# A change to a kernel

A Trainium2 kernel in raw Bass. Each change is traced through the code before it is run; then its result is given, and at the end why.

## The inputs

From the reference program:

~~~python
D_MODEL = 1024
BATCH = 1
SEQ = 512
DEPTH = 1
DEC_BATCH = 8
DEC_SEQ = 8
PAST_LEN = 2048
PAGE_SIZE = 128
N_HEADS = 8
HEAD_DIM = 128
HD_ATT = N_HEADS * HEAD_DIM
ATT_SCALE = HEAD_DIM ** -0.5
N_IDX_HEADS = 8
IDX_DIM = 64
IDX_SCALE = IDX_DIM ** -0.5 * N_IDX_HEADS ** -0.5
TOPK_MAX = 256
Q_BLOCK = 32
N_BUCKETS = 32
MAX_DISTANCE = 128
CHUNK = 128
SG_GROUPS = 8
SG_GROUP_DIM = 128
D_SG = SG_GROUPS * SG_GROUP_DIM
D_FF = 2816
CONV_W = 3
EPS = 1e-6
IN_SPLIT_SIZES = (HD_ATT, HD_ATT, HD_ATT, N_IDX_HEADS * IDX_DIM, N_IDX_HEADS, IDX_DIM, D_SG, D_SG, D_MODEL, D_MODEL)
W_IN_COLS = sum(IN_SPLIT_SIZES)
kernel_name = 'hybrid_dsa_gmlp_convffn_step'
_drawn_inputs = setup_inputs
def setup_inputs(seed: int = 0) -> dict:
    key = jax.random.key(seed)
    ks = jax.random.split(key, 24)
    f32 = jnp.float32
    n_pages = PAST_LEN // PAGE_SIZE
    n_used = DEC_BATCH * n_pages
    n_phys = n_used + n_used // 4
    def nrm(k, shape, scale=1.0):
        return jax.random.normal(k, shape, f32) * scale
    page_table = jax.random.permutation(ks[6], n_phys)[:n_used].reshape(DEC_BATCH, n_pages).astype(jnp.int32)
    return {
        'x_prompt': nrm(ks[0], (BATCH, SEQ, D_MODEL)),
        'x_sample': nrm(ks[1], (DEC_BATCH, DEC_SEQ, D_MODEL)),
        'cache_k': nrm(ks[2], (DEPTH, n_phys, PAGE_SIZE, N_HEADS, HEAD_DIM)),
        'cache_v': nrm(ks[3], (DEPTH, n_phys, PAGE_SIZE, N_HEADS, HEAD_DIM)),
        'cache_idx_k': nrm(ks[4], (DEPTH, n_phys, PAGE_SIZE, IDX_DIM)),
        'state_ffn_conv': nrm(ks[5], (DEPTH, DEC_BATCH, CONV_W - 1, 2 * D_FF)),
        'page_table': page_table,
        'rel_bias': nrm(ks[7], (N_BUCKETS, N_HEADS), 0.5),
        'norm_mix_g': 1.0 + nrm(ks[8], (DEPTH, D_MODEL), 0.05),
        'w_in': nrm(ks[9], (DEPTH, D_MODEL, W_IN_COLS), D_MODEL ** -0.5),
        'sg_norm_g': 1.0 + nrm(ks[10], (DEPTH, D_SG), 0.05),
        'sg_w_s': nrm(ks[11], (DEPTH, SG_GROUPS, CHUNK, CHUNK), CHUNK ** -0.5),
        'sg_b': 1.0 + nrm(ks[12], (DEPTH, SG_GROUPS, CHUNK), 0.05),
        'w_branch_a': nrm(ks[13], (DEPTH, HD_ATT, D_MODEL), HD_ATT ** -0.5),
        'w_branch_b': nrm(ks[14], (DEPTH, D_SG, D_MODEL), D_SG ** -0.5),
        'w_out': nrm(ks[15], (DEPTH, D_MODEL, D_MODEL), D_MODEL ** -0.5),
        'norm_ffn_g': 1.0 + nrm(ks[16], (DEPTH, D_MODEL), 0.05),
        'w_up': nrm(ks[17], (DEPTH, D_MODEL, 2 * D_FF), D_MODEL ** -0.5),
        'ffn_conv_w': nrm(ks[18], (DEPTH, CONV_W, 2 * D_FF), CONV_W ** -0.5),
        'ffn_conv_b': nrm(ks[19], (DEPTH, 2 * D_FF), 0.01),
        'w_down': nrm(ks[20], (DEPTH, D_FF, D_MODEL), D_FF ** -0.5),
        'norm_final_g': 1.0 + nrm(ks[21], (D_MODEL,), 0.05),
    }
def setup_inputs(seed=0):
    import zlib
    import numpy as np
    out = dict(_drawn_inputs(seed))
    spreads = {}
    factors = {'sg_b': 3.138, 'ffn_conv_b': 8.0}
    for name, (base, spread) in spreads.items():
        noise = np.random.default_rng([zlib.crc32(name.encode()), seed]).standard_normal(out[name].shape)
        drawn = base * np.exp(spread * noise) if base else spread * noise
        out[name] = jnp.asarray(drawn.astype(out[name].dtype))
    for name, factor in factors.items():
        out[name] = (out[name] * factor).astype(out[name].dtype)
    return out
~~~

## The kernel

This version passes the check below. Parts that the changes do not touch are left out, as marked.

~~~python
import math
from contextlib import ExitStack
import numpy as np
import concourse.bass as bass
from concourse import mybir
F32 = mybir.dt.float32
F32R = mybir.dt.float32r
I32 = mybir.dt.int32
ALU = mybir.AluOpType
ACT = mybir.ActivationFunctionType
AX_X = mybir.AxisListType.X
P = 128
D = 1024
KT = D // P
TP = 512
NB_, NS = 8, 8
TS = NB_ * NS
T = TP + TS
HALF = T // 2
R = 5
H, HD = 8, 128
IDX = 64
PAGE, NPAGES = 128, 16
PAST = PAGE * NPAGES
NKEY = PAST + NS
NPG = NPAGES + 1
NCOL = NPG * PAGE
FF = 2816
FB = FF // P
TOPK_P, TOPK_S = 128, 256
EPS = 1e-6
ATT_SCALE = HD ** -0.5
IDX_SCALE = IDX ** -0.5 * 8 ** -0.5
NEG = -float(2 ** 120)
MARK = -3.4028234663852886e38
ARENA = 16512
BIASW = 384
COL = dict(q=0, k=1024, v=2048, iq=3072, iw=3584, ik=3592, su=3656, sv=4680, ga=5704, gb=6728)
SP_OFF = [0, 128, 384, 768]
SP_COLS = 1280
_CONST = [('ident', 128), ('newcausal', 8), ('newblock', 64), ('caus', 128), ('bd', 64), ('rep', 64),
          ('swap', 128), ('dup', 128), ('selp', 512), ('selT', 256), ('hmask', 8), ('bucket', BIASW)]
KEPT = 6
# ... lines 44 to 47 left out
NCONST = _at
NKEPT = sum(w for _, w in _CONST[:KEPT])
def shape_constants():
    c = np.zeros((P, NCONST), np.float32)
    def put(name, a):
        o, w = COFF[name]
        a = np.asarray(a, np.float32).reshape(a.shape[0], -1)
        c[:a.shape[0], o:o + w] = a
# ... lines 56 to 73 left out
    put('newcausal', np.where(t[None, :] <= np.tile(t, NB_)[:, None], 0.0, NEG))
# ... lines 75 to 79 left out
    put('rep', (t[:, None] == np.tile(t, NB_)[None, :]).astype(np.float32))
# ... lines 81 to 87 left out
def hybrid_kernel(nc, x_prompt, x_sample, cache_k, cache_v, cache_idx_k, state_ffn_conv, page_table, rel_bias,
# ... lines 89 to 93 left out
    bias_scr = nc.dram_tensor("bias_scratch", (P, H, BIASW), F32, kind="Internal").ap()
    mask_scr = nc.dram_tensor("mask_scratch", (TS, NCOL), F32, kind="Internal").ap()
    sv_scr = nc.dram_tensor("sv_scratch", (R, P, D), F32, kind="Internal").ap()
    side_scr = {k: nc.dram_tensor(f"{k}_scratch", (P, KT, T), F32, kind="Internal").ap() for k in ('ga', 'gb', 'su')}
    x_scr = [nc.dram_tensor(f"x_scratch{i}", (P, KT, T), F32, kind="Internal").ap() for i in range(2)]
    class Singles:
        def __init__(self, banks):
            self.banks, self.fills, self.slots = banks, 0, {}
        def add(self, *name):
            self.slots[name] = (self.fills, self.fills % self.banks, self.fills // self.banks)
            self.fills += 1
    class Pairs:
        def __init__(self):
            self.uses, self.at, self.slots = [0, 0], 0, {}
        def add(self, *name, at=None):
            at = self.at if at is None else at
            self.slots[name] = (at, self.uses[at])
            self.uses[at] += 1
            self.at = 1 - at
# ... lines 113 to 115 left out
    SIDE_B = [(1, 1), (1, 1), (1, 1), (1, 1), (1, 2), (1, 2), (1, 2), (1, 2)]
    SIDE_K = [2, 5, 8, 11, 14]
    SIDE_V = [{8: 1}, {8: 1}, {8: 1}, {8: 1}, {8: 1}, {8: 1}, {8: 1}, {}]
    side_at, todo = {}, list(side)
    def put_side(place, n):
        side_at[place] = [todo.pop(0) for _ in range(n)]
# ... lines 122 to 125 left out
    for G in range(2):
        for kp in SIDE_K:
# ... lines 128 to 188 left out
    for G in range(2):
        for kp in range(NPG):
# ... lines 191 to 215 left out
    for kind in ('wb', 'out'):
# ... lines 217 to 234 left out
    NW, NH = 3, 2
    chunks, slot_value, chunk_list = {}, [0] * NW, []
    def add_chunk(name, loads, last_tile):
        n = len(chunk_list)
        slot_value[n % NW] += 16 * loads
        chunks[name] = (n, slot_value[n % NW])
        chunk_list.append((name, last_tile))
# ... lines 242 to 255 left out
    DOWN = [(0, 0), (1, 0), (0, 1), (1, 1)] + [(c, kh) for c in range(2, 8) for kh in range(2)]
# ... lines 257 to 259 left out
    with ctx:
        def at(name, off, words, dt=F32, rows=P):
            return nc.alloc_sbuf_tensor_at(name, [rows, words], dt, offset=ARENA + 4 * off)
        def blocks(a, n):
            return a.rearrange("p (n c) -> p n c", n=n)
        BLK = KT * T
# ... lines 266 to 280 left out
        ST = at("ST", o_st, 120)
        VT = at("VT", o_vt, 200)
        ones = at("ones", o_ones, P)
        PTAB = at("PTAB", o_ptab, NB_ * NPAGES, I32, 1)
        CST = at("CST", o_cst, NCONST)
        NBr = blocks(at("NBr", o_nbr, 272)[:, :], 2)
        W = [at(f"W{i}", o_w + 2048 * i, 2048) for i in range(NW)]
        WL = [at(f"WL{i}", o_w + 2048 * i, 2048, F32R) for i in range(NW)]
        WH = [at(f"WH{i}", o_wh + 2048 * i, 2048, F32R) for i in range(NH)]
        R1 = at("R1", o_r1, 9728)
        R2 = at("R2", o_r2, 4608)
        SR = at("SR", o_sr, NCOL)
        R3 = at("R3", o_r3, 7424)
        RB = at("RB", o_rb, 2048)
        IKWT = blocks(at("IKWT", o_ikw, 360)[:, :], 5)
        IWS = blocks(at("IWS", o_ikw + 360, 40)[:, :], 5)
        class Act:
            def __init__(self, name, hi, lo, n=KT):
                self.whole = blocks(at(name, lo, n * T)[:, :], n)
                self.hi = blocks(at(name + "_hi", hi, n * T, F32R)[:, :], n)
                self.lo = blocks(at(name + "_lo", lo, n * T, F32R)[:, :], n)
            def hi_block(self, k):
                return self.hi[:, k, :]
            def lo_block(self, k):
                return self.lo[:, k, :]
            def whole_block(self, k):
                return self.whole[:, k, :]
# ... lines 308 to 312 left out
        GAT = blocks(at("GAT", o_xl, BLK)[:, :], KT)
        GBT = blocks(at("GBT", o_xh, BLK)[:, :], KT)
# ... lines 315 to 317 left out
        SQ = [blocks(at(f"SQ{i}", o, BLK)[:, :], KT) for i, o in enumerate((o_xh, o_r1, o_x))]
        YN = SQ[2]
        xT = [xT0, xT1, xT2]
        oaT, obT, mT = oa.whole, ob.whole, mg.whole
        NG = 18
        GA = [[at(f"G{i}{s}", o, 2 * T * n, d) for i, (o, n) in enumerate(((o_r1, NG), (o_xh, FB - NG)))]
              for s, d in (("", F32), ("_hilo", F32R))]
        o_conv = o_r1 + 2 * T * NG
        CV = at("CV", o_conv, 4752)
        RSF = at("RSF", o_conv + 4752, T)
        STH = at("STH", o_tmp, 1496)
        STG = at("STG", o_tmp, 2 * T)
        stage = [STG[:, T * i:T * i + T] for i in range(2)]
        def gated(f, part):
            g, i = (0, f) if f < NG else (1, f - NG)
            return GA[1][g][:, 2 * T * i + T * part:2 * T * i + T * part + T]
        def gated_whole(f):
            g, i = (0, f) if f < NG else (1, f - NG)
            return GA[0][g][:, 2 * T * i + T:2 * T * i + 2 * T]
        def const(name, rows=P):
            o, w = COFF[name]
            return CST[0:rows, o:o + w]
        ident = const('ident')
        XL = blocks(R1[:, 0:5120], 5)
        BV = blocks(R1[:, 5120:8192], H)
        RBB = blocks(R1[0:32, 8192:9216], H)
        VR = blocks(R1[:, 9216:9472], 2)
        RBT = R1[0:32, 9472:9480]
        iqT = blocks(R2[:, 0:2304], 4)
        IKW = R2[:, 2304:2880]
        IKPAD = blocks(R2[:, 2880:3904], 2)
        MS = R3[:, 0:SP_COLS]
        IQB = blocks(R3[:, 1280:1792], 4)
        IQSW = blocks(R3[:, 1792:2048], 4)
        IKN = [R3[:, 2048 + 512 * i:2560 + 512 * i].rearrange("p (j a d) -> p j a d", j=4, a=2) for i in range(4)]
        IKT = [R3[:, 4096 + 512 * i:4608 + 512 * i] for i in range(2)]
        RL = [R3[:, 5120 + 512 * i:5632 + 512 * i] for i in range(2)]
        RL2 = [R3[:, 6144 + 512 * i:6656 + 512 * i] for i in range(2)]
        SWM = blocks(R3[:, 7168:7424], 4)
        IKNEW = blocks(ST[:, 0:32], 4)
        RLN = ST[:, 32:64]
        TMP32 = blocks(ST[:, 64:96], 4)
        IWC = ST[:, 96:100]
# ... lines 361 to 363 left out
        RS = [SR[:, 0:T], RSF[:, :], RSF[:, :]]
        S = SR[0:TS, :]
        BT = blocks(RB[:, 0:2048], H)
        qT = blocks(R2[:, :], H)
        V = blocks(R1[:, 0:4096], 4)
        kT = blocks(R1[:, 4096:8704], H)
        Vn = R1[:, 8704:9728]
        MB = R3[:, 1280:2560]
        L = [R3[:, 2560 + 1280 * i:3840 + 1280 * i] for i in range(2)]
        PT = blocks(R3[:, 5120:7168], 4)
        KO = [R3[:, 5120 + 1024 * i:6144 + 1024 * i] for i in range(2)]
        ring = [R1[:, 1024 * i:1024 * i + 1024] for i in range(8)]
        LS = blocks(R2[:, 0:2 * NCOL], 2)
        OS = [blocks(R2[:, 256 * i:256 * i + 256], 2) for i in range(2)]
        MG = SR
        QN = blocks(R1[:, 8192:8704], H)
        NBd = [R2[:, 4352:4608], at("NBd1", o_ikw, 256)[:, :]]
        PTs = R3[:, 0:2 * NCOL].rearrange("p (g k c) -> p g k c", g=2, k=NPG)
        QB = R3[:, 4352:6400].rearrange("p (g h j c) -> p g h j c", g=2, h=H, j=4)
        kTn = blocks(R3[:, 6400:7424], H)
        KR = [blocks(R1[:, 4096 * i:4096 * i + 4096], 4) for i in range(2)]
        KTB = [a.rearrange("p (n k r) -> p n k r", n=16, r=4) for a in (RB[:, 0:2048], R3[:, 0:2048], R3[:, 2048:4096])]
        SV = blocks(R1[:, 4608:9728], 5)
        SG = R3[:, 0:1024]
        SB = blocks(R3[:, 1024:2048], 8)
        WS = blocks(R3[:, 2048:3072], 8)
        WT = blocks(R3[:, 3072:4096], 8)
        BD = blocks(R3[0:TS, 4096:4608], 8)
        TMPS = [SR[:, 576 * i:576 * i + 576] for i in range(2)]
        JUNK = SR[:, 1152:2176]
        HPb = [[CV[:, 594 * (2 * i + k):594 * (2 * i + k) + 594] for k in range(2)] for i in range(2)]
        CB = [[CV[:, 2376 + 592 * (2 * i + k):2968 + 592 * (2 * i + k)] for k in range(2)] for i in range(2)]
        SRAW = blocks(R1[:, 5760:6528], 6)
        STT_ = STH[:, 0:704]
        HCP = STH[:, 704:792]
        HCS = STH[:, 792:1496]
        CO = blocks(RB[:, 0:896], 7)
        YO = blocks(R1[:, 0:1024 * R], R)
        MX = [ST[:, 24 + 16 * i:28 + 16 * i] for i in range(2)]
        NM = [ST[:, 28 + 16 * i:32 + 16 * i] for i in range(2)]
        SU = [ST[:, 32 + 16 * i:36 + 16 * i] for i in range(2)]
        RC = [ST[:, 36 + 16 * i:40 + 16 * i] for i in range(2)]
        SS = ST[:, 60:65]
        EARLY = ST[:, 112:114]
        PS = ctx.enter_context(nc.psum_tensor("PS", [P, 8, 512], F32))
        sems = {}
        def S_(name):
            if name not in sems:
                sems[name] = ctx.enter_context(nc.semaphore(name))
            return sems[name]
        single_filled = S_("single_filled")
        pair_filled = [S_(f"pair_filled{i}") for i in range(2)]
        single_drained = [S_(f"single_drained{i}") for i in range(4)]
        pair_drained = [S_(f"pair_drained{i}") for i in range(2)]
        weights_in = [S_(f"weights_in{i}") for i in range(NW)]
        idx_in = [[S_(f"idx_pages_in{a}_{i}") for i in range(4)] for a in range(2)]
        page_in = [S_(f"page_in{i}") for i in range(8)]
        block = ctx.enter_context(nc.Block())
        def bank(*n):
            return PS[:, 4 + single.slots[n][1], :]
        def pbank(*n):
            return PS[:, 2 * pair.slots[n][0]:2 * pair.slots[n][0] + 2, :]
        def ptile(*n):
            return pbank(*n)[:, :, 0:HALF]
        def halves(a):
            return a.rearrange("p (a t) -> p a t", a=2)
        def filled(e, *n):
            if n in single.slots:
                e.wait_ge(single_filled, single.slots[n][0] + 1)
            else:
                at, use = pair.slots[n]
                e.wait_ge(pair_filled[at], use + 1)
        def drained(e, *n):
            if n in single.slots:
                e.wait_ge(single_drained[single.slots[n][1]], single.slots[n][2] + 1)
            else:
                at, use = pair.slots[n]
                e.wait_ge(pair_drained[at], use + 1)
        def claim(e, *n):
            if n in single.slots:
                _, k, use = single.slots[n]
                if use:
                    e.wait_ge(single_drained[k], use)
            else:
                k, use = pair.slots[n]
                if use:
                    e.wait_ge(pair_drained[k], use)
        def drains(*n):
            return single_drained[single.slots[n][1]] if n in single.slots else pair_drained[pair.slots[n][0]]
        def width(r):
            return P if r < 4 else TS
        def chunk_used(e, n):
            name, last_tile = chunk_list[n]
            if name[0] == 'dn' and name[2] == 0:
                e.wait_ge(S_("down_halves"), name[1] + 1)
            else:
                filled(e, *last_tile)
        def page_freed(e, seq):
            if seq < 8:
                if seq == 0:
                    filled(e, 'pv', H - 1)
                    e.wait_ge(S_("v_stored"), 32)
                if seq == 4:
                    e.wait_ge(S_("ring_free"), 1)
                return
            G, kind, n = seq // 128, seq // 64 % 2, seq % 64
            if kind == 0 and n >= 8:
                e.wait_ge(S_("k_transposed"), 32 * G + 2 * (n // 4 - 1))
            elif kind == 0:
                e.wait_ge(S_("v_pages_used"), 64 * G - 4 + 4 * (n // 4))
            elif n < 8:
                e.wait_ge(S_("k_transposed"), 32 * G + 30 + 2 * (n // 4))
            else:
                e.wait_ge(S_("v_pages_used"), 64 * G + n - 7)
        def next_chunk(tile):
            n = chunk_of(tile)
            return chunk_list[n + NW][0] if chunk_list[n][1] == tile else None
        def chunk_of(tile):
            return chunks[(tile[0], tile[1])][0] if tile[0] == 'sv' else chunks[(tile[0], tile[1] // 2)][0]
        def chunk_words(name):
            return {'ikw': 72 * KT, 'dn': 11 * P}.get(name[0], 256 * KT)
        POOL_SPLITS = ('k', 'v', 'sv')
        low_count, counts = {}, [0, 0]
        for name, _ in chunk_list:
# ... lines 488 to 490 left out
        def split_low(e, *name):
            n, c = chunks[name][0], chunk_words(name)
            e.wait_ge(S_("high_ready"), n + 1)
            e.tensor_tensor(WL[n % NW][:, 0:c], W[n % NW][:, 0:c], WH[n % NH][:, 0:c].bitcast(F32),
                            ALU.subtract).then_inc(low_count[name][0], 1)
        def down_splits(c):
            return (4 + c,) if c < 2 else (2 * c + 2, 2 * c + 3) if c < 7 else ()
        def split_after(split):
            first, seen = {}, set()
# ... lines 500 to 512 left out
            def after(*tile):
                for n in first.get(tile, ()):
                    if n + 1 < len(chunk_list):
                        split(*chunk_list[n + 1][0])
            return after
        def page_id(e, b, kp):
            return e.value_load(PTAB[0:1, b * NPAGES + kp:b * NPAGES + kp + 1], min_val=0, max_val=n_phys - 1)
        def idx_pages(e, s, a):
            kc, p = s // 4, s % 4
            for j in range(4):
                v = page_id(e, 2 * p + a, 4 * kc + j)
                e.dma_start(IKN[s % 4][:, j, a, :], cache_idx_k[0, bass.ds(v, 1), :, :].rearrange("o p d -> (o p) d"))\
                    .then_inc(idx_in[a][s % 4], 16)
        @block.sync
        def _(sp):
            w_in_v = w_in[0].rearrange("(k p) n -> p k n", p=P)
            def load_chunk(name):
                n = chunks[name][0]
                slot = n % NW
                if n >= NW:
# ... lines 533 to 583 left out
            for k in ('k', 'v', 'sv'):
                for i in range(4):
                    if (k, i) != ('k', 0) and (k, i) != ('sv', 3):
                        load_chunk((k, i))
            def side_loads(*place):
                for tile in side_at.get(place, ()):
                    name = next_chunk(tile)
                    if name:
                        load_chunk(name)
            for h in range(H):
                for i in range(2):
                    side_loads('B', h, i)
            def load_page(seq):
                if seq >= 256:
                    return
                G, kind, n = seq // 128, seq // 64 % 2, seq % 64
                page_freed(sp, seq)
                if kind == 0:
                    bb, kp = n % 4, n // 4
                    v = page_id(sp, 4 * G + bb, kp)
                    sp.dma_start(KR[kp % 2][32 * bb:32 * bb + 32, :, :],
                                 cache_k[0, bass.ds(v, 1)].rearrange("o (k r) h d -> k (o r) (h d)", r=4))\
                        .then_inc(page_in[seq % 8], 16)
                else:
                    v = page_id(sp, 4 * G + n // 16, n % 16)
                    sp.dma_start(ring[seq % 8], cache_v[0, bass.ds(v, 1)].rearrange("o p h d -> (o p) (h d)"))\
                        .then_inc(page_in[seq % 8], 16)
            def load_quad(seq):
                for i in ((0, 2, 1, 3) if seq // 64 % 2 == 0 else range(4)):
                    load_page(seq + i)
            load_quad(0)
            load_quad(4)
            side_loads('start')
            for G in range(2):
                for kp in range(NPAGES):
                    load_quad(128 * G + 4 * kp + 8)
                    if kp:
                        side_loads('K', G, kp - 1)
                side_loads('K', G, NPAGES - 1)
                side_loads('softmax', G, 0)
                side_loads('softmax', G, 1)
                for b in range(4):
                    for kp in range(NPG):
                        if kp < NPAGES:
                            load_page(128 * G + 64 + 16 * b + kp + 8)
                        side_loads('V', G, b, kp)
            side_loads('end')
            filled(sp, *side[-1])
            for i in range(2):
                sp.wait_ge(S_(f"side_stored{i}"), 16 * len(side) // 2)
            for i in range(4):
# ... lines 635 to 638 left out
            sp.dma_start(SV[0:TS, 4, :], sv_scr[4, 0:TS, :]).then_inc(S_("sv_back"), 16)
            sp.dma_start(SG, bass.AP(sg_norm_g.tensor, 0, [[0, P], [1, 1024]])).then_inc(S_("sg_in"), 16)
            sp.dma_start(SB, bass.AP(sg_b.tensor, 0, [[0, P], [1, 1024]]).rearrange("p (g t) -> p g t", g=8))\
                .then_inc(S_("sg_in"), 16)
            sp.dma_start(WS, sg_w_s[0].rearrange("g t s -> t g s")).then_inc(S_("ws_in"), 16)
# ... lines 644 to 689 left out
        def _(pool):
            steps = [0]
            def link(ins):
                steps[0] += 1
                ins.then_inc(S_("pool_step"), 1)
                pool.wait_ge(S_("pool_step"), steps[0])
# ... lines 696 to 710 left out
            pool.wait_ge(S_("bias_out"), 16)
            pool.dma_start(BT, bass.AP(bias_scr.tensor, 127, [[H * BIASW - 1, P], [BIASW, H], [1, 256]]))\
                .then_inc(S_("bt_in"), 16)
            for g in range(2):
                for j in range(4):
                    for b in range(4):
                        pool.dma_start(NBr[32 * j + 8 * b:32 * j + 8 * b + 8, g, :],
                                       bass.AP(bias_scr.tensor, 127 + (4 * g + j) * BIASW,
                                               [[H * BIASW - 1, 8], [1, 136]])).then_inc(S_("nbr_in"), 16)
            drained(pool, 'ikw')
# ... lines 721 to 746 left out
            def bias_mask(h):
                if h:
                    drained(pool, 'pl', h - 1, 3)
                pool.tensor_tensor(MB[:, 0:128], MS[:, 0:128], BT[:, h, 128:256], ALU.add)
                for r in range(1, 4):
                    o = SP_OFF[r] + P * (r - 1)
                    if r > 1:
                        pool.tensor_scalar(MB[:, SP_OFF[r]:o], MS[:, SP_OFF[r]:o], BT[:, h, 0:1], None, ALU.add)
                    last = pool.tensor_tensor(MB[:, o:o + 256], MS[:, o:o + 256], BT[:, h, :], ALU.add)
                last.then_inc(S_("bias_mask_ready"), 1)
# ... lines 757 to 765 left out
            for h in range(1, H):
                bias_mask(h)
                if h % 2 and h < 7:
                    split_low(pool, 'sv', (h + 1) // 2)
            filled(pool, 'pv', H - 1)
            drained(pool, 'pv', H - 1)
            pool.wait_ge(S_("k_stored0"), 48)
            pool.wait_ge(S_("k_stored1"), 32)
            pool.memset(QB, 0.0).then_inc(S_("queries_cleared"), 1)
            link(pool.memset(kTn[:, :, TS:P], 0.0))
            link(pool.tensor_copy(kTn[:, :, 0:TS], kT[:, :, TP:T]))
            link(pool.tensor_copy(QN, qT[:, :, TP:T]))
            pool.memset(ST[0:1, 110:111], 0.0).then_inc(S_("ring_free"), 1)
            pool.wait_ge(S_("sample_mask"), 1)
            pool.dma_start(mask_scr, S).then_inc(S_("mask_out"), 16)
            pool.wait_ge(S_("mask_out"), 16)
            for j in range(4):
                pool.dma_start(MG[32 * j:32 * j + 32, :], mask_scr[0:32, :]).then_inc(S_("mask_in0"), 16)
            pool.wait_ge(S_("sample_queries"), 1)
            pool.wait_ge(S_("nbr_in"), 16 * 32)
            pool.wait_ge(S_("stored_pool"), 32)
            for g in range(2):
                pool.tensor_scalar(NBd[g][:, 0:128], NBr[:, g, 0:128], NBr[:, g, 0:1], None, ALU.subtract)
                pool.tensor_scalar(NBd[g][:, 128:192].rearrange("p (b t) -> p b t", b=8),
                                   NBr[:, g, None, 128:136].broadcast_to([P, 8, 8]), NBr[:, g, 0:1], None,
                                   ALU.subtract)
                pool.memset(NBd[g][:, 192:256], 0.0).then_inc(S_("new_bias"), 1)
            drained(pool, 'kl', 0, NPG - 1)
            for j in range(4):
                pool.dma_start(MG[32 * j:32 * j + 32, :], mask_scr[32:64, :]).then_inc(S_("mask_in1"), 16)
            pool.wait_ge(S_("ws_in"), 16)
            pool.affine_select(out=WS, in_=WS, pattern=[[0, 8], [-1, P]], compare_op=ALU.is_ge, fill=0.0,
                               base=0, channel_multiplier=1).then_inc(S_("ws_causal"), 1)
            pool.wait_ge(S_("sv_normed"), 1)
            pool.dma_start(sgv_sample[0].rearrange("b s d -> (b s) d"), SV[0:TS, 4, :]).then_inc(S_("stored_pool"), 16)
            pool.wait_ge(S_("su_back"), 16)
            for g in range(8):
# ... lines 803 to 808 left out
            def squares_sum(i):
                for k in range(1, 7):
                    pool.wait_ge(S_("squares_act"), (0, 4, 12)[i] + k + 1)
                    pool.tensor_tensor(SQ[i][:, 0, :], SQ[i][:, 0, :], SQ[i][:, k, :], ALU.add)\
                        .then_inc(S_("squares_summed"), 1)
                    pool.wait_ge(S_("squares_summed"), 6 * i - 6 + k)
# ... lines 815 to 842 left out
        def _(pe):
            def done(ins, *n):
                ins.then_inc(single_filled if n in single.slots else pair_filled[pair.slots[n][0]], 1)
            def split(name, width, nk=KT):
                n = chunks[name][0]
                pe.wait_ge(*low_count[name])
                return (blocks(WH[n % NH][:, 0:nk * width], nk), blocks(WL[n % NW][:, 0:nk * width], nk))
            def products(out, wts, cols, x, k, n, tokens, first, last):
                hi, lo = wts
                pe.matmul(out, hi[:, k, cols], x.hi_block(n)[:, tokens], start=first, stop=False)
                pe.matmul(out, hi[:, k, cols], x.lo_block(n)[:, tokens], start=False, stop=False)
                return pe.matmul(out, lo[:, k, cols], x.hi_block(n)[:, tokens], start=False, stop=last)
            def project3(name, wts, cols, x, ready=None):
                claim(pe, *name)
                m = cols.stop - cols.start
                for a in range(2):
                    for k in range(KT):
                        if ready and a == 0:
                            ready(k)
                        last = products(ptile(*name)[0:m, a, :], wts, cols, x, k, k,
                                        slice(HALF * a, HALF * a + HALF), k == 0, k == KT - 1)
                done(last, *name)
            def column(c):
                return slice(P * (c % 2), P * (c % 2) + P)
            def rms_sum(i, k):
                if i and k == 0:
                    pe.wait_ge(S_("squares_summed"), 6 * i)
                elif i or k < 4:
# ... lines 871 to 880 left out
            def row_tile(kind, c, r):
                hi, lo = split((kind, c), 256)
                claim(pe, kind, c, r)
                out, t = pbank(kind, c, r)[0:width(r), 0, 0:256], slice(P * r, P * r + width(r))
                for k in range(KT):
                    pe.matmul(out, xn1.hi_block(k)[:, t], hi[:, k, :], start=(k == 0), stop=False)
                    pe.matmul(out, xn1.hi_block(k)[:, t], lo[:, k, :], start=False, stop=False)
                    last = pe.matmul(out, xn1.lo_block(k)[:, t], hi[:, k, :], start=False, stop=(k == KT - 1))
                done(last, kind, c, r)
            def column_tile(kind, c):
                project3((kind, c), split((kind, c // 2), 256), column(c), xn1)
            def sides(*place):
                for tile in side_at.get(place, ()):
                    (row_tile if tile[0] == 'sv' else column_tile)(*tile)
# ... lines 895 to 999 left out
            def prompt_logits(h):
                for r in range(4):
                    claim(pe, 'pl', h, r)
                    done(pe.matmul(bank('pl', h, r)[:, 0:P * (r + 1)], qT[:, h, P * r:P * r + P],
                                   kT[:, h, 0:P * (r + 1)], start=True, stop=True), 'pl', h, r)
# ... lines 1005 to 1032 left out
            for G in range(2):
                for kp in range(NPAGES):
                    if (G, kp) == (0, 0):
                        pe.wait_ge(S_("sample_queries"), 1)
# ... lines 1037 to 1068 left out
                drained(pe, 'st', G, 1, 4)
                for b in range(4):
                    claim(pe, 'o', G, b)
                    for kp in range(NPG):
                        if kp < NPAGES:
                            seq = 128 * G + 64 + 16 * b + kp
                            pe.wait_ge(page_in[seq % 8], 16 * (seq // 8 + 1))
                            page = ring[seq % 8]
                        else:
                            page = Vn[:, :]
                        for u in range(2):
                            for j in range(4):
                                h = 4 * u + j
                                last = pe.matmul(bank('o', G, b)[32 * j:32 * j + 32, HD * u:HD * u + HD],
                                                 PTs[:, u, kp, 32 * j:32 * j + 32], page[:, HD * h:HD * h + HD],
                                                 start=(kp == 0 and u == 0), stop=(kp == NPG - 1),
                                                 skip_group_check=True)
                        if kp < NPAGES:
                            last.then_inc(S_("v_pages_used"), 1)
                        else:
# ... lines 1089 to 1140 left out
            def down(c, kh):
# ... lines 1142 to 1144 left out
                for a in range(2):
                    out, t = ptile('dn', c)[:, a, :], slice(HALF * a, HALF * a + HALF)
                    for k in range(11):
                        n = 11 * kh + k
                        if c == 0 and a == 0:
                            pe.wait_ge(S_("act_ready"), n + 1)
                        pe.matmul(out, hi[:, k, :], gated(n, 0)[:, t], start=(n == 0), stop=False)
# ... lines 1152 to 1180 left out
        def _(act):
            def split_high(*name):
                n, value = chunks[name]
                act.wait_ge(weights_in[n % NW], value)
                if n >= NH:
                    chunk_used(act, n - NH)
                c = chunk_words(name)
                act.activation(WH[n % NH][:, 0:c], W[n % NW][:, 0:c], ACT.Copy).then_inc(S_("high_ready"), 1)
            def square(i, kind, c):
                if kind:
                    drained(act, kind, c)
                act.activation(SQ[i][:, c, :], xT[i][:, c, :], ACT.Square).then_inc(S_("squares_act"), 1)
            def root(i):
                drained(act, 'rms', i, 0)
                drained(act, 'rms', i, 1)
                act.activation(RS[i], RS[i], ACT.Sqrt).then_inc(S_("rms_root"), 1)
            def high(x, k, ready, value, signal):
                act.wait_ge(S_(ready), value)
                act.activation(x.hi_block(k), x.whole_block(k), ACT.Copy).then_inc(S_(signal), 1)
# ... lines 1200 to 1217 left out
            def sides(*place):
                for tile in side_at.get(place, ()):
                    side_tile(*tile)
            def query(c):
                after('q', c)
                filled(act, 'q', c)
                act.activation(halves(qT[:, c, :]), ptile('q', c), ACT.Copy, scale=ATT_SCALE).then_inc(drains('q', c), 1)
# ... lines 1225 to 1254 left out
            for s in range(18):
# ... lines 1256 to 1260 left out
                if 1 <= s < 17:
# ... lines 1262 to 1268 left out
                    act.activation(RL2[(s - 1) % 2], bank('s1', s - 1), ACT.Relu).then_inc(drains('s1', s - 1), 1)
                if s % 2 == 1 and s < 16:
                    query(s // 2)
            filled(act, 's1n')
# ... lines 1273 to 1278 left out
            for r in range(R):
                for q in range(2):
                    filled(act, 'kt', r, q)
                    if r >= 2 and q == 0:
                        act.wait_ge(S_(f"k_stored{r % 2}"), 16 * (r // 2))
                    act.activation(KO[r % 2][0:width(r), 512 * q:512 * q + 512], bank('kt', r, q)[0:width(r)],
                                   ACT.Copy).then_inc(drains('kt', r, q), 1)
            def prompt_exp(h):
                act.wait_ge(S_("max_ready"), h + 1)
                for r in range(4):
                    n, o = P * (r + 1), SP_OFF[r]
                    last = act.activation(L[h % 2][:, o:o + n], L[h % 2][:, o:o + n], ACT.Exp,
                                          bias=NM[h % 2][:, r:r + 1], accum_out=SU[h % 2][:, r:r + 1])
                last.then_inc(S_("exp_done"), 1)
# ... lines 1293 to 1322 left out
            for G in range(2):
                for bb in range(4):
                    for j in range(4):
                        t = TP + 32 * G + 8 * bb
                        last = act.activation(QB[32 * bb:32 * bb + 32, G, :, j, 8 * bb:8 * bb + 8],
                                              qT[32 * j:32 * j + 32, :, t:t + 8], ACT.Copy)
            last.then_inc(S_("sample_queries"), 1)
            sides('start')
            for G in range(2):
                for kp in range(NPAGES):
                    sides('K', G, kp)
                act.wait_ge(S_("sample_max"), G + 1)
                for g in range(2):
                    act.activation(LS[:, g, :], LS[:, g, :], ACT.Exp, bias=NM[0][:, g:g + 1],
                                   accum_out=SU[0][:, g:g + 1]).then_inc(S_("sample_exp"), 1)
# ... lines 1338 to 1380 left out
            def gated_high(f):
                act.wait_ge(S_("act_whole"), f + 1)
                act.activation(gated(f, 0), gated_whole(f), ACT.Copy).then_inc(S_("act_high"), 1)
            for f in range(FB):
                for k in range(2):
# ... lines 1386 to 1393 left out
                    act.activation(hp[:, 514:594].rearrange("p (b c) -> p b c", b=8)[:, :, 2:10],
                                   pt[:, 1, TP - HALF:HALF].rearrange("p (b c) -> p b c", b=8), ACT.Copy)\
                        .then_inc(drains('up', f, k), 1)
                    if k == 1 and f:
                        gated_high(f - 1)
                    drained(act, 'up', f, k)
# ... lines 1400 to 1419 left out
        def _(dve):
            steps = [0]
            def link(ins):
                steps[0] += 1
                ins.then_inc(S_("dve_step"), 1)
                dve.wait_ge(S_("dve_step"), steps[0])
            def low(x, k, ready, value, signal):
                dve.wait_ge(S_(ready), value)
                dve.tensor_tensor(x.lo_block(k), x.whole_block(k), x.hi_block(k).bitcast(F32), ALU.subtract)\
                    .then_inc(S_(signal), 1)
            after = split_after(lambda *name: split_low(dve, *name) if name[0] not in POOL_SPLITS else None)
            def squares_low():
                for k in range(4, 8):
                    dve.tensor_tensor(SQ[0][:, k, :], xT0[:, k, :], xT0[:, k, :], ALU.mult)\
                        .then_inc(S_("squares_dve"), 1)
# ... lines 1435 to 1441 left out
                def whole(k):
                    dst = YN if i == 2 else (xn1, xn2)[i].whole
                    dve.scalar_tensor_tensor(dst[:, k, :], xT[i][:, k, :], VT[:, gcol + k:gcol + k + 1], RS[i],
                                             ALU.mult, ALU.mult).then_inc(S_("xn_whole"), 1)
# ... lines 1446 to 1493 left out
            def prompt_best(r):
                n, o = P * (r + 1), SP_OFF[r]
                for k in range(TOPK_P // 8):
                    link(dve.max(MAX8P, MS[:, o:o + n]))
                    link(dve.match_replace(MS[:, o:o + n], MAX8P, MS[:, o:o + n], MARK))
                dve.tensor_scalar(MS[:, o:o + n], MS[:, o:o + n], MARK, NEG, ALU.not_equal, ALU.mult)\
                    .then_inc(S_("prompt_mask"), 1)
# ... lines 1501 to 1530 left out
            def sample_best(n):
                for _ in range(min(n, rounds[0])):
                    rounds[0] -= 1
                    link(dve.max(MAX8, S[:, 0:NKEY]))
                    link(dve.match_replace(S[:, 0:NKEY], MAX8, S[:, 0:NKEY], MARK))
            sample_best(18)
            def prompt_max(h):
                dve.wait_ge(S_("bias_mask_ready"), h + 1)
                for r in range(4):
                    n, o = P * (r + 1), SP_OFF[r]
                    filled(dve, 'pl', h, r)
                    dve.tensor_tensor_reduce(out=L[h % 2][:, o:o + n], in0=bank('pl', h, r)[:, 0:n], in1=MB[:, o:o + n],
                                             scale=1.0, scalar=MARK, op0=ALU.add, op1=ALU.max,
                                             accum_out=MX[h % 2][:, r:r + 1]).then_inc(drains('pl', h, r), 1)
                drained(dve, 'pl', h, 3)
                dve.tensor_scalar(NM[h % 2], MX[h % 2], -1.0, None, ALU.mult).then_inc(S_("max_ready"), 1)
# ... lines 1547 to 1565 left out
            dve.tensor_tensor(S[:, PAST:PAST + TS].rearrange("p (b t) -> p b t", b=8),
                              const('newblock', TS).rearrange("p (b t) -> p b t", b=8),
                              M8[:, None, :].broadcast_to([TS, 8, 8]), ALU.add).then_inc(S_("sample_mask"), 1)
            def splits(*place):
                for tile in side_at.get(place, ()):
                    after(*tile)
            splits('start')
            for G in range(2):
                def logits(kp):
                    filled(dve, 'kl', G, kp)
                    if kp == 0:
                        dve.wait_ge(S_(f"mask_in{G}"), 64)
                    for g in range(2):
                        last = dve.scalar_tensor_tensor(LS[:, g, P * kp:P * kp + P],
                                                        bank('kl', G, kp)[:, P * g:P * g + P],
                                                        NBr[:, g, 0:1], MG[:, P * kp:P * kp + P], ALU.add, ALU.add)
                    last.then_inc(drains('kl', G, kp), 1)
                def transposed(kp):
                    for bb in range(4):
                        seq = 128 * G + 4 * kp + bb
                        dve.wait_ge(page_in[seq % 8], 16 * (seq // 8 + 1))
                    for u in range(2):
                        n = 2 * kp + u
                        if n in (1, 2):
                            if G == 0:
                                filled(dve, 'pv', H - 1)
                            else:
                                filled(dve, 'o', 0, 3)
                        if n >= 3:
                            if n % 2 == 0:
                                filled(dve, 'kl', G, (n - 3) // 2)
                            else:
                                dve.wait_ge(S_("k_half_used"), 16 * G + (n - 3) // 2 + 1)
                        elif G and n == 0:
                            filled(dve, 'kl', 0, NPAGES - 1)
                        dve.transpose(KTB[n % 3].rearrange("p n k r -> p r n k"), KR[kp % 2][:, :, 512 * u:512 * u + 512]
                                      .rearrange("p r (n d) -> p r n d", n=16))\
                            .then_inc(S_("k_transposed"), 1)
                for kp in range(NPAGES):
                    transposed(kp)
                    if kp >= 2:
# ... lines 1607 to 1631 left out
                for b in range(4):
                    for kp in range(NPAGES):
                        splits('V', G, b, kp)
                    filled(dve, 'o', G, b)
# ... lines 1636 to 1640 left out
                    last.then_inc(drains('o', G, b), 1)
                    splits('V', G, b, NPAGES)
            for k in range(8):
                low(oa, k, "oa_high", k + 1, "oa_split")
# ... lines 1645 to 1704 left out
            def residual(kind, x, back, c):
                filled(dve, kind, c)
                dve.wait_ge(S_(back), 16)
                dve.tensor_tensor(halves(x[:, c, :]), halves(x[:, c, :]), ptile(kind, c), ALU.add)\
                    .then_inc(drains(kind, c), 1)
# ... lines 1710 to 1719 left out
            def gated_low(f):
                dve.wait_ge(S_("act_high"), f + 1)
                dve.tensor_tensor(gated(f, 1), gated_whole(f), gated(f, 0).bitcast(F32), ALU.subtract)\
                    .then_inc(S_("act_ready"), 1)
# ... lines 1724 to 1763 left out
def window(c):
    return bass.AP(c.tensor, c.offset + 514, [c.ap[0], [10, 8], [1, 8]])
_INS = ['x_prompt', 'x_sample', 'cache_k', 'cache_v', 'cache_idx_k', 'state_ffn_conv', 'page_table', 'rel_bias',
        'norm_mix_g', 'w_in', 'sg_norm_g', 'sg_w_s', 'sg_b', 'w_branch_a', 'w_branch_b', 'w_out', 'norm_ffn_g',
        'w_up', 'ffn_conv_w', 'ffn_conv_b', 'w_down', 'norm_final_g']
_OUTS = [(1, TP, D), (NB_, NS, D), (1, 1, TP, H, HD), (1, 1, TP, H, HD), (1, 1, TP, IDX), (1, 1, 2, 2 * FF),
         (1, NB_, NS, H, HD), (1, NB_, NS, H, HD), (1, NB_, NS, IDX), (1, NB_, 2, 2 * FF), (1, NB_, NS, D)]
def kernel(**inputs):
# ... lines 1772 to 1775 left out
    for name in _INS:
        a = np.ascontiguousarray(inputs[name])
        arrays[f"in_{name}"] = a
        args.append(nc.dram_tensor(f"in_{name}", a.shape, mybir.dt.from_np(a.dtype), kind="ExternalInput").ap())
    c = shape_constants()
    arrays["in_consts"] = c
    args.append(nc.dram_tensor("in_consts", c.shape, F32, kind="ExternalInput").ap())
    for i, shape in enumerate(_OUTS):
        args.append(nc.dram_tensor(f"out_{i}", shape, F32, kind="ExternalOutput").ap())
# ... lines 1785 to 1788 left out
~~~

## The check

Each version is built for the chip and then run in the instruction-level simulator with its race detector on. The run must end, and the outputs must be finite and agree with the reference within bounds. A version can fail by a data race, a semaphore race, a deadlock, NaN or inf, wrong values, a read of memory that it has not written, or a refusal by the build. The simulator fills memory that was never written with NaN and refuses most reads of bytes that still belong to an earlier tile. The race detector takes semaphore waits and drains, with what follows from them, as order. Queue order serves between TensorE's matmuls and transposes, except in the row-tile case below; on another engine it does not order a compute instruction's write after an earlier compute instruction's read, whatever the distance. It also counts as data races, when nothing orders them, two engines on one PSUM bank and 32-partition quadrant, reads included; two matmuls from different row tiles of one tiling mode into one bank and quadrant; and two Pool instructions in which different Q7 cores both read or both write the same 16 partitions, the cores being counted from each operand's start partition. A wait on an engine's compute instruction covers its earlier compute instructions. Most reads of SBUF or PSUM bytes last written under another tensor's name are refused, padding included.

## Change 1, to the kernel above

~~~diff
--- before.py
+++ after.py
@@ -417,6 +417,7 @@
         pair_drained = [S_(f"pair_drained{i}") for i in range(2)]
         weights_in = [S_(f"weights_in{i}") for i in range(NW)]
         idx_in = [[S_(f"idx_pages_in{a}_{i}") for i in range(4)] for a in range(2)]
+        key_in = [[S_(f"key_page_in{i}_{bb}") for bb in range(4)] for i in range(2)]
         page_in = [S_(f"page_in{i}") for i in range(8)]
         block = ctx.enter_context(nc.Block())
         def bank(*n):
@@ -460,10 +461,10 @@
                 filled(e, *last_tile)
         def page_freed(e, seq):
             if seq < 8:
-                if seq == 0:
+                if seq % 4 in (0, 2) and seq < 4:
                     filled(e, 'pv', H - 1)
                     e.wait_ge(S_("v_stored"), 32)
-                if seq == 4:
+                if seq in (4, 6):
                     e.wait_ge(S_("ring_free"), 1)
                 return
             G, kind, n = seq // 128, seq // 64 % 2, seq % 64
@@ -523,6 +524,21 @@
                 v = page_id(e, 2 * p + a, 4 * kc + j)
                 e.dma_start(IKN[s % 4][:, j, a, :], cache_idx_k[0, bass.ds(v, 1), :, :].rearrange("o p d -> (o p) d"))\
                     .then_inc(idx_in[a][s % 4], 16)
+        def load_page(e, seq):
+            if seq >= 256:
+                return
+            G, kind, n = seq // 128, seq // 64 % 2, seq % 64
+            page_freed(e, seq)
+            if kind == 0:
+                bb, kp = n % 4, n // 4
+                v = page_id(e, 4 * G + bb, kp)
+                e.dma_start(KR[kp % 2][32 * bb:32 * bb + 32, :, :],
+                            cache_k[0, bass.ds(v, 1)].rearrange("o (k r) h d -> k (o r) (h d)", r=4))\
+                    .then_inc(key_in[kp % 2][bb], 16)
+            else:
+                v = page_id(e, 4 * G + n // 16, n % 16)
+                e.dma_start(ring[seq % 8], cache_v[0, bass.ds(v, 1)].rearrange("o p h d -> (o p) (h d)"))\
+                    .then_inc(page_in[seq % 8], 16)
         @block.sync
         def _(sp):
             w_in_v = w_in[0].rearrange("(k p) n -> p k n", p=P)
@@ -593,24 +609,9 @@
             for h in range(H):
                 for i in range(2):
                     side_loads('B', h, i)
-            def load_page(seq):
-                if seq >= 256:
-                    return
-                G, kind, n = seq // 128, seq // 64 % 2, seq % 64
-                page_freed(sp, seq)
-                if kind == 0:
-                    bb, kp = n % 4, n // 4
-                    v = page_id(sp, 4 * G + bb, kp)
-                    sp.dma_start(KR[kp % 2][32 * bb:32 * bb + 32, :, :],
-                                 cache_k[0, bass.ds(v, 1)].rearrange("o (k r) h d -> k (o r) (h d)", r=4))\
-                        .then_inc(page_in[seq % 8], 16)
-                else:
-                    v = page_id(sp, 4 * G + n // 16, n % 16)
-                    sp.dma_start(ring[seq % 8], cache_v[0, bass.ds(v, 1)].rearrange("o p h d -> (o p) (h d)"))\
-                        .then_inc(page_in[seq % 8], 16)
             def load_quad(seq):
-                for i in ((0, 2, 1, 3) if seq // 64 % 2 == 0 else range(4)):
-                    load_page(seq + i)
+                for i in range(2 if seq // 64 % 2 == 0 else 4):
+                    load_page(sp, seq + i)
             load_quad(0)
             load_quad(4)
             side_loads('start')
@@ -625,7 +626,9 @@
                 for b in range(4):
                     for kp in range(NPG):
                         if kp < NPAGES:
-                            load_page(128 * G + 64 + 16 * b + kp + 8)
+                            seq = 128 * G + 64 + 16 * b + kp + 8
+                            if seq // 64 % 2 or seq % 4 < 2:
+                                load_page(sp, seq)
                         side_loads('V', G, b, kp)
             side_loads('end')
             filled(sp, *side[-1])
@@ -772,15 +775,14 @@
             pool.wait_ge(S_("k_stored0"), 48)
             pool.wait_ge(S_("k_stored1"), 32)
             pool.memset(QB, 0.0).then_inc(S_("queries_cleared"), 1)
+            load_page(pool, 2)
+            load_page(pool, 3)
             link(pool.memset(kTn[:, :, TS:P], 0.0))
             link(pool.tensor_copy(kTn[:, :, 0:TS], kT[:, :, TP:T]))
             link(pool.tensor_copy(QN, qT[:, :, TP:T]))
             pool.memset(ST[0:1, 110:111], 0.0).then_inc(S_("ring_free"), 1)
-            pool.wait_ge(S_("sample_mask"), 1)
-            pool.dma_start(mask_scr, S).then_inc(S_("mask_out"), 16)
-            pool.wait_ge(S_("mask_out"), 16)
-            for j in range(4):
-                pool.dma_start(MG[32 * j:32 * j + 32, :], mask_scr[0:32, :]).then_inc(S_("mask_in0"), 16)
+            load_page(pool, 6)
+            load_page(pool, 7)
             pool.wait_ge(S_("sample_queries"), 1)
             pool.wait_ge(S_("nbr_in"), 16 * 32)
             pool.wait_ge(S_("stored_pool"), 32)
@@ -790,9 +792,15 @@
                                    NBr[:, g, None, 128:136].broadcast_to([P, 8, 8]), NBr[:, g, 0:1], None,
                                    ALU.subtract)
                 pool.memset(NBd[g][:, 192:256], 0.0).then_inc(S_("new_bias"), 1)
+            for kp in range(2, NPAGES):
+                load_page(pool, 4 * kp + 2)
+                load_page(pool, 4 * kp + 3)
             drained(pool, 'kl', 0, NPG - 1)
             for j in range(4):
                 pool.dma_start(MG[32 * j:32 * j + 32, :], mask_scr[32:64, :]).then_inc(S_("mask_in1"), 16)
+            for kp in range(NPAGES):
+                load_page(pool, 128 + 4 * kp + 2)
+                load_page(pool, 128 + 4 * kp + 3)
             pool.wait_ge(S_("ws_in"), 16)
             pool.affine_select(out=WS, in_=WS, pattern=[[0, 8], [-1, P]], compare_op=ALU.is_ge, fill=0.0,
                                base=0, channel_multiplier=1).then_inc(S_("ws_causal"), 1)
@@ -1072,7 +1080,7 @@
                     for kp in range(NPG):
                         if kp < NPAGES:
                             seq = 128 * G + 64 + 16 * b + kp
-                            pe.wait_ge(page_in[seq % 8], 16 * (seq // 8 + 1))
+                            pe.wait_ge(page_in[seq % 8], 16 * (8 * G + (16 * b + kp) // 8 + 1))
                             page = ring[seq % 8]
                         else:
                             page = Vn[:, :]
@@ -1327,7 +1335,12 @@
                         last = act.activation(QB[32 * bb:32 * bb + 32, G, :, j, 8 * bb:8 * bb + 8],
                                               qT[32 * j:32 * j + 32, :, t:t + 8], ACT.Copy)
             last.then_inc(S_("sample_queries"), 1)
+            act.wait_ge(S_("sample_mask"), 1)
+            act.dma_start(mask_scr, S).then_inc(S_("mask_out"), 16)
             sides('start')
+            act.wait_ge(S_("mask_out"), 16)
+            for j in range(4):
+                act.dma_start(MG[32 * j:32 * j + 32, :], mask_scr[0:32, :]).then_inc(S_("mask_in0"), 16)
             for G in range(2):
                 for kp in range(NPAGES):
                     sides('K', G, kp)
@@ -1582,8 +1595,7 @@
                     last.then_inc(drains('kl', G, kp), 1)
                 def transposed(kp):
                     for bb in range(4):
-                        seq = 128 * G + 4 * kp + bb
-                        dve.wait_ge(page_in[seq % 8], 16 * (seq // 8 + 1))
+                        dve.wait_ge(key_in[kp % 2][bb], 16 * (8 * G + kp // 2 + 1))
                     for u in range(2):
                         n = 2 * kp + u
                         if n in (1, 2):
~~~

### Trace

1. The hunks, in order.
- `key_in[i][bb]`: eight new semaphores.
- `page_freed`: seq 0 and 2 wait for `pv` and `v_stored`; seq 4 and 6 wait for `ring_free`.
- `load_page` takes an engine. Key pages signal `key_in[kp % 2][bb]`, V pages `page_in[seq % 8]`.
- sp: `load_quad` issues two key pages or four V pages; the V loop filters on `seq % 4 < 2`.
- pool: the mask round trip leaves. Pages 2, 3, 6, 7, then kp 2..15, then all of G=1 enter (KR partitions 64..127).
- pe: V-page wait count changed.
- act: takes the `mask_scr` write and the first four MG loads (SR).
- dve: `transposed` waits on `key_in`.

2. Coverage of pages. For G=0, sp issues 0, 1, 4, 5 and then `load_quad(4*kp + 8)`. kp=0 gives 8, 9; kp=13 gives 60, 61; kp=14 and 15 give V pages 64..71 in full. The V loop gives 72..127, then of 128..135 only 128, 129, 132, 133. G=1 continues from 136. Pool issues 2, 3, 6, 7, then 10, 11 up to 62, 63, then 130, 131 up to 190, 191. V pages end at 255; beyond that `seq >= 256` returns. Each page is loaded exactly once.

3. Semaphore values. `key_in[i][bb]` gets kp = i, i+2, ..., eight per G. The dve wait for kp=0 is 16, for kp=15 is 16·8, for G=1 kp=0 is 16·9, for G=1 kp=15 is 16·16. All match. `page_in[s]` gets only V pages, eight per G: the pe wait for b=0, kp=0 is 16; b=3, kp=15 has 63//8+1 = 8; G=1 begins at 9. These match too.

4. Could two DMAs in flight share one semaphore? The Trainium skill on DMA says that partial increments of two in-flight DMAs can fill one wait. For `key_in`, page kp+2 is issued after `k_transposed >= 32G + 2*(kp+1)`, which follows dve's wait on page kp. For G=1 the first pages wait on `v_pages_used` 60 or 64, and V loads come after `k_transposed` 30 or 32. For V, `64*G + n - 7` follows pe's wait on page n-8. One DMA per semaphore at a time, so closed.

5. Pool's writes into R1. Pages 2 and 3 go to KR[0], R1[0:4096], the prompt's V. The branch `seq % 4 in (0, 2) and seq < 4` gives seq 2 both waits, and seq 3 follows on the same engine. Pages 6 and 7 go to KR[1], R1[4096:8192], the prompt's kT. Pool has passed `k_stored0`, `k_stored1`, and its two copies are `link`ed; seq 6 waits `ring_free`, raised by pool's preceding memset. Both closed. Middle trip: seq 34 (kp=8) waits `k_transposed >= 14`, meaning kp=6 is fully transposed from KR[0]. G=1 seq 130 waits 60: ring slots 0..3 last held V pages 56..59. Seq 134 waits 64, for slots 4..7.

6. V loads over pool-written keys: seq 64 waits for 30 transposes, and dve had waited on all four `key_in[0][bb]` for kp=14. Closed by the loop over `bb`.

7. Does pool see PTAB as loaded? Its load is in left-out lines. Index pages are loaded through `page_id`, so their issuers read PTAB; pe's index work precedes `pv`, and pool waits `filled(pool, 'pv', H - 1)`. The order follows through that chain. The operand is a dynamic DRAM slice, F32 to F32, with no transpose: legal on Pool.

8. Act's mask write. It waits `sample_mask`, raised by dve's last write of S. MG overwrites rows 0..63 of S, which the first DMA reads; `act.wait_ge(S_("mask_out"), 16)` stands between. Rows 64..127 of SR held RS[0], whose dve reads precede `sample_mask`. The shapes are unchanged.

9. Pool later reads `mask_scr[32:64]` with no `mask_out` wait of its own. It waits `drained(pool, 'kl', 0, NPG - 1)`; dve's logits waited `mask_in0` 64, whose DMAs act issued after `mask_out`. That wait also covers dve's reads of the first MG before the overwrite. Closed.

10. Order that the removed block used to give: dve's `mask_in0` wait used to follow pool's QN copy of qT. LS at kp=0, g=1 writes R2[2176:2304], overlapping qT block 3's columns 512..575 at R2[2240:2304], which pool reads for QN. Is that still ordered? A kp=1 key page is needed before `transposed(1)` ends, and pool issues pages 6 and 7 after the link on QN; sp's page 4 needs `ring_free` too. The printed loop keeps logits to kp >= 2, after `transposed(1)`. Ordered through `key_in[1][2]`.

11. Pool's NBd writes no longer follow `sample_mask`. NBd[0] is R2[4352:4608], the tail of qT block 7. Its readers are pe's logits (before `pv`), act's QB copies (`sample_queries` is still waited) and pool's own QN copy (linked). NBd[1] covers IKWT's first 256 words; the wait `stored_pool` 32 remains, and pool has waited on dve's `pl` drains, so dve reads from the index stage are covered. Any dve read of IKWT in the left-out lines just before `sample_mask` cannot be checked, though that stage works on S. No printed conflict.

12. Deadlock at the start. Pool's kp=3 load waits for `k_transposed` 4, and transpose n=3 needs `k_half_used` 1 from pe. Pe needs `sample_queries`, which precedes pool's loop. Act's `sample_queries` precedes its new wait on `sample_mask`, so pool is not held by it. Dve reaches `sample_mask` before `splits('start')`, so act's wait needs nothing printed after it.

13. Act issues the MG loads after `sides('start')`. Those tiles need sp's loads, dve's splits (before logits) and pe. None needs `mask_in0`, as dve's first wait on it is in `logits(0)`. The body of `side_tile` is left out.

14. Deadlock at G=1. Pool issues `mask_in1` before its G=1 keys, so dve's G=1 logits can proceed. Seq 130 waits on pe's V phase, which needs act's softmax and sp's V pages. Pool's later work begins with `ws_in`, loaded by sp after `side[-1]`. The sv splits of pool are done by the end of the head loop. No cycle.

15. Forecast. No fault follows from the printed lines. The riskiest new access is the overwrite by LS of qT, which pool reads for QN, now without the pool-issued `mask_in0`; it is closed by `dve.wait_ge(key_in[kp % 2][bb], ...)` on pages 6 and 7. What risk remains lies in unseen dve and pe lines near the start of the sample phase. A pass is expected.

Verdict before the run: it passes the check (chance of passing: 85 in 100).

### Result

The version passed the check. It also gave the right result on a Trainium2 chip.

## Why change 1 passed

A near version failed with a data race:

~~~text
RaceCondition: Single-core race (core 0)
WRITE(R1_63) without proper synchronization with prior op READ(R1_63) that updates v_stored to 16, but this WRITE only waited on v_stored >= 0. Both are SDMA packets (numbered per (queue, engine) ring, over the whole run, in the order their producers registered them): prior is packets on SWDGE queue 0 (qPoolDynamic) engines 0,1,2,3,4,5,6,7,8,9,10,11,12,13,14,15 (#105 on engine 0); current is packets on SWDGE queue 0 (qPoolDynamic) engines 0,1,2,3,4,5,6,7,8,9,10,11,12,13,14,15 (#107 on engine 0): the two DMAs spray these bytes over their engines differently (or the simulator does not know which [cut]
[cut]
~~~

From that version to this one:

~~~diff
--- before.py
+++ after.py
@@ -418,4 +418,5 @@
         weights_in = [S_(f"weights_in{i}") for i in range(NW)]
         idx_in = [[S_(f"idx_pages_in{a}_{i}") for i in range(4)] for a in range(2)]
+        key_in = [[S_(f"key_page_in{i}_{bb}") for bb in range(4)] for i in range(2)]
         page_in = [S_(f"page_in{i}") for i in range(8)]
         block = ctx.enter_context(nc.Block())
@@ -461,8 +462,8 @@
         def page_freed(e, seq):
             if seq < 8:
-                if seq == 0:
+                if seq % 4 in (0, 2) and seq < 4:
                     filled(e, 'pv', H - 1)
                     e.wait_ge(S_("v_stored"), 32)
-                if seq == 4:
+                if seq in (4, 6):
                     e.wait_ge(S_("ring_free"), 1)
                 return
@@ -534,5 +535,5 @@
                 e.dma_start(KR[kp % 2][32 * bb:32 * bb + 32, :, :],
                             cache_k[0, bass.ds(v, 1)].rearrange("o (k r) h d -> k (o r) (h d)", r=4))\
-                    .then_inc(page_in[seq % 8], 16)
+                    .then_inc(key_in[kp % 2][bb], 16)
             else:
                 v = page_id(e, 4 * G + n // 16, n % 16)
@@ -1080,5 +1081,5 @@
                         if kp < NPAGES:
                             seq = 128 * G + 64 + 16 * b + kp
-                            pe.wait_ge(page_in[seq % 8], 16 * (seq // 8 + 1))
+                            pe.wait_ge(page_in[seq % 8], 16 * (8 * G + (16 * b + kp) // 8 + 1))
                             page = ring[seq % 8]
                         else:
@@ -1595,6 +1596,5 @@
                 def transposed(kp):
                     for bb in range(4):
-                        seq = 128 * G + 4 * kp + bb
-                        dve.wait_ge(page_in[seq % 8], 16 * (seq // 8 + 1))
+                        dve.wait_ge(key_in[kp % 2][bb], 16 * (8 * G + kp // 2 + 1))
                     for u in range(2):
                         n = 2 * kp + u
~~~

The easiest break was pool's new page 2. It writes `KR[0]`, which is `R1[:, 0:4096]`, the bytes of the prompt's `V`. `filled` and `drained` on `'pv'`, already present in pool's stream, order the tensor engine's use of `V`. They do not order the DMAs that store `V`. The line that does is `if seq % 4 in (0, 2) and seq < 4:`, which makes pool execute `e.wait_ge(S_("v_stored"), 32)` before page 2. Page 3 follows on the same issuing engine.

The near version had `if seq == 0:`, so only sp waited. Its message names a READ of R1 that updates `v_stored` to 16, and a WRITE that waited on `v_stored >= 0`, both on qPoolDynamic. The write is likely page 2; the message does not name the instruction. The deciding rule is in the message and in the Trainium skill's DMA page: sharing a queue does not order two DMAs that may spray the shared bytes over their engines differently, while the full completion count waited on by the issuing engine does. Sp's wait gives pool nothing.

For pages 6 and 7, pool raises `ring_free` itself after its linked copies, so that added wait repeats an order pool already had. The `key_in` lines keep key pages off the V pages' semaphores. What a run does with the `page_freed` line but without `key_in` is not run.

The trace in hindsight. The forecast was right. Step 5 decided it: it gives seq 2 both waits, `pv` and `v_stored`, and lets seq 3 follow on the same engine, which is the order the near version lacked. Step 15 ranked the `LS` overwrite of `qT` as the riskiest access, while the near run failed at the pages of step 5. Steps 7, 11, 12 and 13 rest partly on left-out lines (the PTAB load, dve's index stage, pe's logits, `side_tile`), and step 10 on the body under `if kp >= 2:`. The pass settles these for the simulator: no race or deadlock arose there. The chip run gave the right result too, though one right run proves no ordering.

To carry over. When DMA loads move to another issuing engine, check that this engine itself waits for the full completion count of earlier DMAs that read the overwritten bytes, or for something that follows from that count, since the old issuer's wait alone does not order them, nor does a shared DMA queue when the two DMAs may spray these bytes over their engines differently.
